# A change to a kernel

A Trainium2 kernel in raw Bass. Each change is traced through the code before it is run; then its result is given, and at the end why.

## The inputs

From the reference program:

~~~python
D_MODEL = 1024
BATCH = 1
SEQ = 256
DEPTH = 1
CHUNK = 64
N_META = 16
Q_BLOCK = 128
SB_HEADS = 8
SB_HEAD_DIM = 64
SB_WIDTH = SB_HEADS * SB_HEAD_DIM
MLA_HEADS = 8
MLA_Q_LORA = 384
MLA_KV_LORA = 256
MLA_NOPE = 64
MLA_ROPE = 32
MLA_V = 64
MLA_WIDTH = MLA_HEADS * MLA_V
ROPE_THETA = 10000.0
N_BRANCH = 2
IN_COLS = 3 * SB_WIDTH + MLA_Q_LORA + MLA_KV_LORA + MLA_ROPE + N_BRANCH * D_MODEL
D_FF = 2816
EPS = 1e-6
NEG_INF = -1e30
PAD_CHUNK_ID = 2 ** 30
N_HEADS = 8
HEAD_DIM = 64
ATTN_WIDTH = N_HEADS * HEAD_DIM
CONV_WIDTH = D_MODEL // 2
CONV_KERNEL = 31
N_EXPERTS = 32
TOP_K = 4
D_EXPERT = D_MODEL
SWIGLU_LIMIT = 7.0
SWIGLU_ALPHA = 1.702
MOE_BLOCK = 128
RMS_EPS = 1e-5
LN_EPS = 1e-5
N_MOD = 6
COL_SIZES = (CONV_WIDTH, CONV_WIDTH,
             ATTN_WIDTH, ATTN_WIDTH, ATTN_WIDTH,
             N_HEADS,
             D_MODEL, D_MODEL)
IN_COLS_2 = sum(COL_SIZES)
_drawn_inputs = setup_inputs
def setup_inputs(seed=0):
    out = dict(first_inputs(seed))
    for name, value in second_inputs(seed + 1).items():
        if name != "x":
            out[name + "_2"] = value
    return out
def setup_inputs(seed=0):
    import zlib
    import numpy as np
    out = dict(_drawn_inputs(seed))
    spreads = {}
    factors = {'ffn1_pre_g': 3.162,
     'ffn1_post_g': 4.167,
     'mix_pre_g': 2.759,
     'b_gate': 7.509,
     'q_norm_g': 8.0,
     'kv_norm_g': 8.0,
     'mix_post_g': 3.677,
     'ffn2_pre_g': 5.335,
     'ffn2_post_g': 7.506,
     'b_ada_2': 3.853,
     'norm1_g_2': 8.0,
     'conv_b_2': 55.12,
     'conv_ln_g_2': 38.978,
     'conv_ln_b_2': 64.0,
     'norm2_g_2': 3.195,
     'b_router_2': 29.313,
     'b_exp_in_2': 23.69,
     'b_exp_out_2': 64.0}
    for name, (base, spread) in spreads.items():
        noise = np.random.default_rng([zlib.crc32(name.encode()), seed]).standard_normal(out[name].shape)
        drawn = base * np.exp(spread * noise) if base else spread * noise
        out[name] = __import__('jax').numpy.asarray(drawn.astype(out[name].dtype))
    for name, factor in factors.items():
        out[name] = (out[name] * factor).astype(out[name].dtype)
    return out
~~~

## The kernel

This version passes the check below. Parts that the changes do not touch are left out, as marked.

~~~python
import concourse.bass as bass
from concourse import mybir
from concourse.alu_op_type import AluOpType as ALU
from contextlib import ExitStack
import numpy as np
P = 128
D = 1024
KD = D // P
SEQ = 256
META = 16
TOK = SEQ + META
FF = 2816
NF = FF // P
HEADS = 8
E = 32
TOPK = 4
EPS1 = 1e-6
EPS2 = 1e-5
# ... lines 19 to 24 stand in the diff
RING = 6
SLOTS = 12
SPLIT_BUFS = 3
SLOT_TOK = 64
MAX_BLOCKS = E + SEQ * TOPK // SLOT_TOK
NEG = -1e30
FFN_PIECES = NF + NF // 2
MIX1_BLOCKS = 448
# ... lines 33 to 38 left out
MIX2_AT = FFN2_AT + FFN_PIECES
# ... lines 40 to 68 left out
    at = 0
# ... lines 70 to 80 left out
    at = 0
# ... lines 82 to 89 left out
def shape_constants():
    c = np.zeros((P, NCONST), np.float32)
    def put(name, a):
        at, n = CONST[name]
# ... lines 94 to 114 left out
    sel = np.zeros((HEADS, HEADS * 128))
# ... lines 116 to 122 left out
def build(nc, xT_in, stream, ada, c_in, cols_in, const_in, w_exp_in, w_exp_out, b_exp, out):
# ... lines 124 to 127 left out
    AX = mybir.AxisListType
    PE_, ACT_, DVE_, SP_ = (ENG.PE, ENG.Activation, ENG.DVE, ENG.SP)
    ctx = ExitStack()
    with ctx:
        def sb(name, shape, dt=f32):
            return ctx.enter_context(nc.sbuf_tensor(name, shape, dt))
        def sem(name):
            return ctx.enter_context(nc.semaphore(name))
        place = [-(-nc.sbuf_base // 64) * 64]
        def at_place(name, shape, dt=f32, over=None):
            size = int(np.prod(shape[1:])) * 4
            offset = place[0] if over is None else over
            if over is None:
                place[0] += size
            return nc.alloc_sbuf_tensor_at(name, shape, dt, offset=offset), offset
# ... lines 143 to 146 left out
        ARENA = 16896
        arena, arena_at = at_place("arena", [P, ARENA])
# ... lines 149 to 160 left out
        rstd = sb("rstd", [P, TOK])
# ... lines 162 to 165 left out
        bank = [ctx.enter_context(nc.psum_tensor(f"bank{i}", [P, 512], f32)) for i in range(8)]
        def const(name, lo=0, hi=None, rows=P):
            at, n = CONST[name]
            return cst[0:rows, at + lo:at + (n if hi is None else hi)]
        def vec(name, i=0, n=1, rows=P):
            at, _ = COLS[name]
            return col[0:rows, at + i:at + i + n]
# ... lines 173 to 175 left out
            def take(self, *shape):
                n = int(np.prod(shape))
                v = self.whole[:, self.at:self.at + n]
                self.at += n
                assert self.at <= self.whole.shape[1], (self.at, self.whole.shape)
                if len(shape) == 2:
                    v = v.rearrange("p (a b) -> p a b", a=shape[0])
                if len(shape) == 3:
                    v = v.rearrange("p (a b c) -> p a b c", a=shape[0], b=shape[1])
                return v
# ... lines 186 to 196 left out
        smx = sm_area.take(2, 2)
        ssum = sm_area.take(2, 2)
# ... lines 199 to 213 left out
        BIAS_AT = ARENA - 3 * D // 2
        bias, _ = at_place("bias", [P, 3 * D], bf16, over=arena_at + BIAS_AT * 4)
# ... lines 216 to 242 left out
        a = Area(arena)
        ca = a.take(CT, SEQ + CONV_K - 1)
        conv_s = ca[:, :, 0:SEQ]
        cv = a.take(CT, SEQ)
        csg = a.take(2, SEQ)
        q2 = a.take(4, SEQ)
        k2 = a.take(4, SEQ)
        w2v = a.take(2, 512)
# ... lines 251 to 257 stand in the diff
        p2 = a.take(2, 384)
        pt2 = a.take(2, 384)
        mt2 = a.take(2, SEQ)
        x_out2 = graw2[:, 0:8, :]
# ... lines 262 to 268 stand in the diff
        a = Area(arena)
        h2n = a.take(2, D)
        acc = a.take(KD, SEQ)
        lgt = a.take(2, E)
        msk = a.take(2, E)
        S = a.take(2, SLOT_TOK)
        SG = a.take(2, 2, SLOT_TOK)
        onehot1, onehot2 = (at_place(f"onehot{i}", [P, SLOT_TOK], bf16,
                                     over=arena_at + (a.at + (i - 1) * SLOT_TOK // 2) * 4)[0] for i in (1, 2))
# ... lines 278 to 303 left out
        act_chain = sem("act_chain")
        dve_chain = sem("dve_chain")
        n_sq = sem("norm_squares")
        n_sum = sem("norm_sum")
        n_rs = sem("norm_rstd")
        n_out = sem("normed")
        x_high = sem("x_high")
# ... lines 311 to 317 stand in the diff
            for name, n in parts:
                found[name] = at
                at += n
            return found
        AT = {
            n_sq: bases(("f1_pre", 8), ("f1_post", 8), ("mix_pre", 8), ("cq", 3), ("ckv", 2), ("mix_post", 8),
                        ("f2_pre", 8), ("f2_post", 8), ("n1", 8), ("ln_var", 4), ("n2", 8), ("final", 8)),
            n_sum: bases(*((n, 1) for n in ("f1_pre", "f1_post", "mix_pre", "cq", "ckv", "mix_post", "f2_pre",
                                            "f2_post", "n1", "ln_mean", "ln_var", "n2", "final"))),
            n_out: bases(("f1_pre", 8), ("mix_pre", 8), ("cq", 3), ("ckv", 2), ("f2_pre", 8), ("n1", 8),
                         ("ln_var", 4), ("n2", 8)),
            proj: bases(("lat", 7), ("qk", 8), ("v", 1), ("uq", 8), ("ukv", 5), ("gates", 16), ("o1", 8),
# ... lines 330 to 332 left out
        AT[n_rs] = {n: v - (v > AT[n_sum]["ln_mean"]) for n, v in AT[n_sum].items() if n != "ln_mean"}
        AT[x_split] = bases(("f1_pre", KD), ("mix_pre", KD), ("f2_pre", KD), ("n1", KD), ("w2", KD))
# ... lines 335 to 347 left out
        evac = {n: sem(f"evac_{n}") for n in ("lat", "qk", "v", "uq", "ukv", "gates", "o1", "w1",
                                              "conv", "qk2", "v2", "f", "gates2", "o2", "w2")}
# ... lines 350 to 358 left out
        soft = {k: {n: sem(f"{n}_{k}") for n in ("scores", "maxed", "exped", "normed", "pt", "pt_v", "pt_a",
# ... lines 360 to 363 left out
        conv_done = sem("conv_done")
        ln_in = sem("ln_in")
        ln_sigmoid = sem("ln_sigmoid")
        conv_out = sem("conv_out")
        logf_ready = sem("logf_ready")
        logf_t = sem("logf_t")
        logf_n = sem("logf_n")
        f_sums = sem("f_sums")
        f_out = sem("f_out")
# ... lines 373 to 473 left out
        def _(pe):
            mm = nc.tensor.matmul
            pe.wait_ge(const_sem, 16)
            def norm_sum(n, tiles, width, squares=sq):
                for m in range(tiles):
                    pe.wait_ge(n_sq, AT[n_sq][n] + m + 1)
                    last = mm(bank[7][:, 0:width], const("ones"), squares[:, m, 0:width],
                              start=(m == 0), stop=(m == tiles - 1))
                last.then_inc(n_sum, 1)
# ... lines 483 to 548 left out
                def take(self, n=1):
                    p, c = self.b // BLK, (self.b % BLK) * P
                    begins = self.b % BLK == 0
                    parts = None
                    if p in ORDER:
                        b = BUF[p]
                        parts = w_hi[:, b, c:c + n * P], w_lo[:, b, c:c + n * P]
                    if begins:
                        if p in POOL_ORDER:
                            pe.wait_ge(w_split, (POOL_ORDER[p] + 1) * RESTS)
                        elif p in ORDER:
                            pe.wait_ge(w_lower, ORDER[p] + 1)
                        else:
                            pe.wait_ge(slot_in[p % RING], 16 * loads_of(p))
                    self.b += n
                    return ring[:, p % RING, c:c + n * P], parts, int(begins)
# ... lines 565 to 579 left out
            def natural(cur, n_k, parts, ready):
                for k in range(n_k):
                    w, w_parts, back = cur.take(4)
                    for n, (o, lhs) in enumerate(parts):
                        x = lhs(k)
                        flags = (k == 0, k == n_k - 1)
                        if isinstance(x, tuple):
                            begin, last = three(o, *x, *w_parts, *flags)
                        else:
                            begin = last = mm(o, x, w, start=flags[0], stop=flags[1])
                        if n == 0 and back + cur.owed:
                            begin.then_inc(freed, back + cur.owed)
                            cur.owed = 0
                last.then_inc(ready, 1)
# ... lines 594 to 608 left out
            def split_x(k, lo, hi):
                return x_hi[:, k, lo:hi], x_lo[:, k, lo:hi]
# ... lines 611 to 660 left out
            def z(h):
# ... lines 662 to 664 left out
                X, Y = bank[h % 2], bank[2 + h % 2]
                pos = (64 * j, 0)
                kk, qq = rows(sb_k[:, m, :], j), rows(sb_q[:, m, :], j)
                mm(X[:, 0:256], kk[:, META:META + P], qq, start=True, stop=False, tile_position=pos,
                   skip_group_check=True)
                mm(X[:, 256:384], kk[:, META + P:TOK], qq[:, P:SEQ], start=False, stop=False, tile_position=pos,
                   skip_group_check=True)
                mm(Y[0:META, 0:256], kk[:, 0:META], qq, start=True, stop=False, tile_position=pos,
                   skip_group_check=True).then_inc(z_ready, 1)
            def suffix(h):
                pe.wait_ge(sp_done, h + 1)
                X, Y, sp_ = bank[h % 2], bank[2 + h % 2], t_sp[:, h % 2, :]
                tri, no = const("neg_tri_ge"), const("neg_ones")
                kw = dict(start=False, skip_group_check=True)
# ... lines 679 to 685 left out
            def pv(h, v, ready, parts):
# ... lines 687 to 689 left out
                for n, (vt, n_rows, ap, lo) in enumerate(parts):
                    last = mm(o[:, lo:SEQ], v[0:n_rows, vt, 64 * h:64 * h + 64], ap,
                              start=(n == 0), stop=(n == len(parts) - 1), tile_position=pos,
                              skip_group_check=True)
# ... lines 694 to 712 left out
            def scores_mla(h):
                m, j = h // 2, h % 2
                if h >= 2:
                    pe.wait_ge(soft["mla"]["maxed"], h - 1)
                if h == 0:
                    pe.wait_ge(at_done, HEADS)
                    pe.wait_ge(roped, 2)
                Bk = bank[h % 2]
# ... lines 721 to 728 left out
                last.then_inc(soft["mla"]["scores"], 1)
            def transposes(kind, h, p, parts):
# ... lines 731 to 737 left out
                    last = nc.tensor.transpose(o, i, const("ident"))
                last.then_inc(s["pt"], 1)
# ... lines 740 to 776 left out
            out_proj("o1", lambda k: y_sb[:, k, :], lambda k: y_mla[:, k, :], lambda: pe.wait_ge(y_out, 4),
                     lambda: (pe.wait_ge(soft["mla"]["y"], 4)))
# ... lines 779 to 786 left out
            norm_sum("f2_post", KD, SEQ)
            norm_sum("n1", KD, SEQ)
            cur = Cursor(MIX2_AT)
            x2 = lambda k: split_x(k, 0, SEQ)
            four_tiles(cur, [bank[i][:, 0:SEQ] for i in range(4)], "n1", 0, SEQ, (1, 3), w_split, POOL_ORDER, RESTS)
            for m in range(2, CT):
                pe.wait_ge(evac["conv"], m - 1)
                tile(cur, bank[2 * (m % 2)][:, 0:SEQ], x2, KD)
                tile(cur, bank[2 * (m % 2) + 1][:, 0:SEQ], x2, KD, proj)
            pe.wait_ge(x_whole, KD)
            for k in range(KD):
# ... lines 798 to 837 stand in the diff
                p = p2[:, h % 2, :]
                b2 = bank[2]
                transposes("fa", h, p, ((b2[:, 0:P], p[:, 0:P]), (b2[:, P:256], p[:, P:256]),
                                        (b2[:, 256:384], p[:, 256:384])))
            def pv_fa(h):
                s = soft["fa"]
                pe.wait_ge(s["pt_v"], h + 1)
                if h % 2 == 0 and h >= 4:
# ... lines 846 to 871 stand in the diff
                tile(cur, bank[4 + m % 2][:, 0:SEQ], x2 if m else lambda k: split_x_first("w2", k, 0, SEQ), KD, proj)
            norm_sum("n2", KD, SEQ, sq_n2)
            pe.wait_ge(x_whole, 2 * KD)
            for t in range(2):
                for k in range(KD):
                    last = mm(bank[t][:, 0:E], n2_out[:, k, t * P:t * P + P], vec("w_router", k * E, E),
                              start=(k == 0), stop=(k == KD - 1))
# ... lines 879 to 890 left out
            mm(bank[6][:, 2 * E:3 * E], const("ones"), msk[:, 1, :], start=False, stop=True,
               **kw).then_inc(counted, 1)
# ... lines 893 to 902 left out
            mm(bank[0][0:1, 2 * width:2 * width + 1], nb_col[0:E, :], const("ones", 0, 1, E),
               start=False, stop=True, **kw).then_inc(table_sums, 1)
# ... lines 905 to 916 left out
                    last = nc.tensor.transpose(bank[1][:, c * P:c * P + P], xg[:, c * P:c * P + P], const("ident"))
                return last
            def first(e, ks):
                for k in ks:
                    pe.wait_ge(slot_in[k], e * 16 + (loaded[k] + 16))
                    for gu in range(2):
                        for j, pos, pr in halves:
                            c0 = gu * D + j * 512
# ... lines 925 to 943 left out
            with pe.Fori(0, n_blocks) as g:
                e = pe.value_load(block_i[0:1, bass.ds(g, 1)], min_val=0, max_val=E - 1)
                pe.wait_ge(m_oh1, g + 1)
                for gu in range(2):
                    for j, pos, pr in halves:
                        c0 = gu * D + j * 512
# ... lines 950 to 977 left out
                for k in range(KD):
# ... lines 979 to 981 left out
                    for j, pos, pr in halves:
                        c0 = (k % 2) * D + j * 512
# ... lines 984 to 995 left out
        def _(act):
            A = nc.scalar.activation
            act.dma_start(cst[:, 0:NFIRST], const_in[:, 0:NFIRST]).then_inc(const_sem, 16)
            seen = [0]
            def link(ins):
                seen[0] += 1
                ins.then_inc(act_chain, 1)
                act.wait_ge(act_chain, seen[0])
            tables = [None]
            def use(which):
                if tables[0] != which:
                    tables[0] = which
                    if isinstance(which, str):
                        act.preload_act_table_set(which)
                    else:
                        act.preload_act_table(which)
            def squares(n, tiles, src, after=None, first=0):
                for m in range(tiles):
                    if after is not None:
                        act.wait_ge(after, m + 1)
                    s = src(m)
                    A(sq[:, first + m, 0:s.shape[1]], s, ACT.Square).then_inc(n_sq, 1)
            def root(n, width, mean, eps, ps=None):
                use("natural_log_exp_and_others")
                act.wait_ge(n_sum, AT[n_sum][n] + 1)
                ps = bank[7] if ps is None else ps
                link(A(rtmp[:, 0:width], ps[:, 0:width], ACT.Ln, scale=1.0 / mean, bias=const(eps)))
                A(rstd[:, 0:width], rtmp[:, 0:width], ACT.Exp, scale=-0.5).then_inc(n_rs, 1)
            def split_piece(p, it=None):
                n = 0 if it is None else it
                act.wait_ge(slot_in[p % RING], 16 * n + 16 * loads_of(p))
                if last_user(p) is not None:
                    act.wait_ge(freed, n * RING + (RING - 1 + last_user(p) + 2))
                A(w_hi[:, BUF[p], :], ring[:, p % RING, :], ACT.Copy).then_inc(w_high, 1)
# ... lines 1030 to 1119 left out
            def gate_evac(i, which):
                act.wait_ge(proj, AT[proj][which] + i + 1)
                if which == "gates":
                    A(graw[:, i, :], bank[6 + i % 2][:, 0:SEQ], ACT.Identity,
                      bias=vec("b_gate", i)).then_inc(evac[which], 1)
# ... lines 1125 to 1132 left out
            def softplus_part(h):
                act.wait_ge(z_ready, h + 1)
                X, Y, e_ = bank[h % 2], bank[2 + h % 2], t_e[:, h % 2, :]
                A(e_[:, 0:384], X[:, 0:384], ACT.Abs)
                link(A(e_[0:META, 384:640], Y[0:META, 0:256], ACT.Abs))
                for func, kw in ((ACT.Exp, dict(scale=-1.0)), (ACT.Ln, dict(bias=const("one")))):
                    A(e_[:, 0:384], e_[:, 0:384], func, **kw)
                    kw = dict(kw, bias=const("one", rows=META)) if "bias" in kw else kw
# ... lines 1141 to 1144 left out
            def attend_exp(h):
# ... lines 1146 to 1149 left out
                X, Y, e_, t = bank[h % 2], bank[2 + h % 2], t_e[:, h % 2, :], t_a[:, h % 2, :]
# ... lines 1151 to 1153 left out
                A(t[:, 256:384], e_[:, 256:384], ACT.Exp).then_inc(at_done, 1)
# ... lines 1155 to 1174 left out
            def soft_exp(kind, h, p, split):
                s = soft[kind]
                act.wait_ge(s["maxed"], h + 1)
                pp, i = p[:, h % 2, :], h % 2
                A(pp[:, 0:split], pp[:, 0:split], ACT.Exp, bias=smx[:, i, 0:1], accum_out=ssum[:, i, 0:1])
                A(pp[:, split:], pp[:, split:], ACT.Exp, bias=smx[:, i, 1:2],
                  accum_out=ssum[:, i, 1:2]).then_inc(s["exped"], 1)
            soft_exp("mla", 0, p_sb, 144)
            for h in range(HEADS):
# ... lines 1184 to 1187 left out
                act.wait_ge(soft["mla"]["pt"], h + 1)
                if h >= 2:
                    act.wait_ge(soft["mla"]["pv"], h - 1)
                A(pt_sb[0:META, h % 2, 384:640], bank[3][0:META, 0:256], ACT.Copy)\
                    .then_inc(soft["mla"]["pt_a"], 1)
# ... lines 1193 to 1195 left out
            for m in range(KD):
                if m in (4, 6):
                    split_piece(FFN2_AT + (m - 4) // 2)
                act.wait_ge(proj, AT[proj]["w1"] + m + 1)
                b = bank[4 + m % 2][:, 0:SEQ]
                A(sq[:, m, 0:SEQ], b, ACT.Square).then_inc(n_sq, 1)
                A(mix_o[:, m, :], b, ACT.Copy).then_inc(evac["w1"], 1)
# ... lines 1203 to 1214 left out
            for m in range(KD):
                act.wait_ge(x_split, AT[x_split]["n1"] + m + 1)
# ... lines 1217 to 1219 left out
            for m in range(CT):
                if m:
                    split_piece(MIX2_AT + m + 2)
                act.wait_ge(proj, AT[proj]["conv"] + m + 1)
                if m >= 2:
                    act.wait_ge(evac["conv"], m - 1)
                A(csg[:, m % 2, :], bank[2 * (m % 2) + 1][:, 0:SEQ], ACT.Sigmoid).then_inc(conv_sig, 1)
            use("natural_log_exp_and_others")
            act.wait_ge(proj, AT[proj]["f"] + 1)
            link(A(lf[0:8, :], bank[6][0:8, 0:SEQ], ACT.Identity, bias=vec("b_forget", rows=8)))
            link(A(lft[0:8, :], lf[0:8, :], ACT.Abs))
            link(A(lft[0:8, :], lft[0:8, :], ACT.Exp, scale=-1.0))
# ... lines 1232 to 1275 stand in the diff
            open_gates("gates2", graw2, range(3, KD))
            use("natural_log_exp_and_others")
            for m in range(KD):
                if m % 2 == 0 and m:
                    split_piece(at_piece + m // 2 + 2)
                act.wait_ge(evac["o2"], m + 1)
                A(x_hi[:, m, 0:SEQ], x_out2[:, m, :], ACT.Copy).then_inc(x_high, 1)
            for m in range(KD):
                if m in (0, 2):
                    split_piece(at_piece + 6 + m // 2)
                act.wait_ge(evac["w2"], m + 1)
                A(sq_n2[:, m, :], real(res[:, m, :]), ACT.Square).then_inc(n_sq, 1)
# ... lines 1288 to 1290 left out
            for t in range(2):
                A(tope[:, t, 0:TOPK], top[:, t, 0:TOPK], ACT.Exp, bias=tops[:, t, 0:1],
                  accum_out=tops[:, t, 1:2]).then_inc(top_exp, 1)
# ... lines 1294 to 1300 left out
            A(xg, bank[7][:, :], ACT.Copy).then_inc(m_xg, 1)
            act.wait_ge(counts_ready, 1)
            n_blocks = act.value_load(count_i[0:1, E:E + 1], min_val=E, max_val=MAX_BLOCKS)
            with act.Fori(0, n_blocks) as g:
                act.wait_ge(m_gl, g + 1)
                A(eg, gl, ACT.Sigmoid, scale=1.702).then_inc(m_eg, 1)
                act.wait_ge(m_gath, g + 2)
                act.wait_ge(m_xt, g + 1)
                A(xg, bank[0][:, :], ACT.Copy).then_inc(m_xg, 1)
                act.wait_ge(m_hmt, g + 1)
                A(hmT[:, :, :, :].rearrange("p a b c -> p (a b c)"), bank[4][:, :], ACT.Copy).then_inc(m_hms, 1)
                act.wait_ge(m_xt, g + 2)
                act.wait_ge(m_comb, g * 2 + 2)
                A(ST[:, :, :].rearrange("p a b -> p (a b)"), bank[0][:, 0:256], ACT.Copy).then_inc(m_sts, 1)
                act.wait_ge(m_y, g + 1)
                A(ye, bank[5][:, :], ACT.Copy).then_inc(m_ys, 1)
            use("natural_log_exp_and_others")
            for n, m in enumerate(FIN_ORDER):
                act.wait_ge(fin_x, n + 1)
                A(sq[:, n, 0:SEQ], fin[:, m, :], ACT.Square).then_inc(n_sq, 1)
            root("final", SEQ, D, "eps2")
        @block.gpsimd
        def _(pool):
            for p in POOL_PIECES:
                pool.wait_ge(w_high, ORDER[p] + 1)
                for c in range(0, PIECE, REST_COLS):
                    nc.gpsimd.tensor_tensor(w_lo[:, BUF[p], c:c + REST_COLS], ring[:, p % RING, c:c + REST_COLS],
                                            w_hi[:, BUF[p], c:c + REST_COLS].bitcast(f32),
                                            ALU.subtract).then_inc(w_split, 1)
        @block.vector
        def _(dve):
            V = nc.vector
            seen = [0]
            def link(ins, *waits):
                seen[0] += 1
                ins.then_inc(dve_chain, 1)
                dve.wait_ge(dve_chain, seen[0])
            def mark(ins):
                seen[0] += 1
                ins.then_inc(dve_chain, 1)
            def settle():
                dve.wait_ge(dve_chain, seen[0])
            def stt(out_, in0, scalar, in1, op0, op1):
                return V.scalar_tensor_tensor(out=out_, in0=in0, scalar=scalar, in1=in1, op0=op0, op1=op1)
            def ts(out_, in0, s1, s2, op0, op1=None):
                if op1 is None:
                    return V.tensor_scalar(out_, in0, s1, None, op0)
                return V.tensor_scalar(out_, in0, s1, s2, op0, op1)
            tt = V.tensor_tensor
# ... lines 1350 to 1361 left out
            def normed(n, tiles, src, gain, dst, then=lambda m: None):
                dve.wait_ge(n_rs, AT[n_rs][n] + 1)
                for m in range(tiles):
                    s = src(m)
                    stt(dst(m), s, gain(m), rstd[:, 0:s.shape[1]], ALU.mult, ALU.mult).then_inc(n_out, 1)
# ... lines 1367 to 1369 left out
            def residual(n, src, gain, into, upd):
                dve.wait_ge(n_rs, AT[n_rs][n] + 1)
                at = seen[0]
                def add(m):
# ... lines 1374 to 1392 left out
            def ada_tile(n):
# ... lines 1394 to 1396 left out
                V.tensor_tensor_reduce(out=ada_t, in0=ada_w[:, n % 2, :], in1=c_all, scale=1.0, scalar=0.0,
                                       op0=ALU.mult, op1=ALU.add,
                                       accum_out=mod[:, n:n + 1]).then_inc(ada_used, 1)
# ... lines 1400 to 1462 left out
            tt(uq[:, 4:6, :], uq[:, 4:6, :], uq[:, 6:8, :], ALU.add).then_inc(roped, 1)
            def softplus(h):
                dve.wait_ge(e_done, h + 1)
                X, Y = bank[h % 2], bank[2 + h % 2]
# ... lines 1467 to 1471 left out
                tt(s[:, 256:384], s[:, 256:384], const("strict"), ALU.mult).then_inc(sp_done, 1)
            def cap_diagonal(h):
                dve.wait_ge(la_ready, h + 1)
                X, e_ = bank[h % 2], t_e[:, h % 2, :]
                tt(e_[:, 0:128], X[:, 0:128], const("cap"), ALU.min)
                tt(e_[:, 256:384], X[:, 256:384], const("cap"), ALU.min).then_inc(cap_done, 1)
# ... lines 1478 to 1484 left out
            def soft_norm(kind, h, p, split):
                s = soft[kind]
                dve.wait_ge(s["exped"], h + 1)
# ... lines 1488 to 1490 left out
                ts(pp[:, split:], pp[:, split:], srec[:, i, 1:2], None, ALU.mult).then_inc(s["normed"], 1)
            def soft_max(kind, h, p, split):
                pp, i = p[:, h % 2, :], h % 2
                mark(V.reduce_max(smx[:, i, 0:1], pp[:, 0:split], AX.X))
                mark(V.reduce_max(smx[:, i, 1:2], pp[:, split:], AX.X))
                settle()
                ts(smx[:, i, :], smx[:, i, :], -1.0, None, ALU.mult).then_inc(soft[kind]["maxed"], 1)
            def mla_scores(h):
                dve.wait_ge(soft["mla"]["scores"], h + 1)
                if h >= 2:
                    dve.wait_ge(soft["mla"]["pt"], h - 1)
# ... lines 1502 to 1504 left out
            dve.wait_ge(av_done, HEADS)
            mla_scores(0)
            for h in range(HEADS):
# ... lines 1508 to 1510 left out
                dve.wait_ge(soft["mla"]["pt"], h + 1)
                if h >= 2:
                    dve.wait_ge(soft["mla"]["pv"], h - 1)
                V.tensor_copy(pt_sb[:, h % 2, 0:384], bank[2][:, 0:384]).then_inc(soft["mla"]["pt_v"], 1)
                if h % 2 == 0 and 8 + h <= 12:
                    rest(MIX1_GATES[(8 + h) // 2 + 1])
            def gated(n, gr, tmp, to, then=lambda m: None):
                for m in range(KD):
                    dve.wait_ge(proj, AT[proj][n] + m + 1)
# ... lines 1520 to 1526 left out
                    tt(to[:, m, 0:SEQ], tmp[:, 0, :], tmp[:, 1, :], ALU.add).then_inc(evac[n], 1)
# ... lines 1528 to 1536 left out
            normed("f2_pre", KD, lambda m: real(res[:, m, :]), lambda m: vec("f2_pre", m),
                   lambda m: x_all[:, m, 0:SEQ], lower("f2_pre", x_all, SEQ, META))
            dve.wait_ge(c_silu, 2)
            ffn(1, FFN2_AT, SEQ)
            dve.wait_ge(ada_used, ADA_TILES)
            link(tt(mod, mod, vec("b_ada", 0, 48), ALU.add))
            link(ts(g1s, mod[:, 8:16], 1.0, None, ALU.add))
            link(ts(g2s, mod[:, 32:40], 1.0, None, ALU.add))
            mark(tt(g1s, g1s, vec("n1_g", 0, 8), ALU.mult))
            mark(tt(g2s, g2s, vec("n2_g", 0, 8), ALU.mult))
            residual("f2_post", lambda m: nrm[:, m, 0:SEQ], lambda m: half_f2[:, m:m + 1],
# ... lines 1548 to 1553 stand in the diff
                    ALU.add, ALU.subtract).then_inc(x_split, 1)
            normed("n1", KD, lambda m: real(res[:, m, :]), lambda m: g1s[:, m:m + 1], lambda m: x_mix2[:, m, :],
                   shifted_lower)
            for m in range(CT):
                dve.wait_ge(conv_sig, m + 1)
                tt(ca[:, m, CONV_K - 1:], bank[2 * (m % 2)][:, 0:SEQ], csg[:, m % 2, :], ALU.mult)\
                    .then_inc(evac["conv"], 1)
# ... lines 1561 to 1567 stand in the diff
                        return
                    m, k = taps.pop(0)
# ... lines 1570 to 1621 stand in the diff
                r = real(res[:, m, :])
                stt(r, bank[4 + m % 2][:, 0:SEQ], mod[:, 16 + m:17 + m], r, ALU.mult, ALU.add)\
                    .then_inc(evac["w2"], 1)
            dve.wait_ge(evac["w2"], KD)
            normed("n2", KD, lambda m: real(res[:, m, :]), lambda m: g2s[:, m:m + 1],
                   lambda m: n2_out[:, m, :])
            mark(V.memset(acc, 0.0))
            mark(V.memset(ye, 0.0))
            mark(V.memset(ST, 0.0))
# ... lines 1631 to 1696 left out
            def where(g):
                e_ = dve.value_load(block_i[0:1, bass.ds(g, 1)], min_val=0, max_val=E - 1)
                b_ = dve.value_load(block_i[0:1, bass.ds(g + width, 1)], min_val=0, max_val=3)
# ... lines 1700 to 1707 left out
                return V.tensor_scalar(to[0:3 * E, :], const("ones", 0, SLOT_TOK, 3 * E),
                                       cst[0:3 * E, bass.ds(e_ + CONST["eye3"][0], 1)], None, ALU.mult)
# ... lines 1710 to 1717 left out
            V.tensor_scalar(onehot1[0:3 * E, :], const("ones", 0, SLOT_TOK, 3 * E), const("eye3", 0, 1, 3 * E), None,
                            ALU.mult).then_inc(m_oh1, 1)
# ... lines 1720 to 1792 left out
    at = np.cumsum([0, 512, 512, 512, 384, 256, 32, 2048])
# ... lines 1794 to 1806 left out
    at = np.cumsum([0, 512, 512, 512, 512, 512, 8, 1024, 1024])
# ... lines 1808 to 1847 left out
~~~

## The check

Each version is built for the chip and then run in the instruction-level simulator with its race detector on. The run must end, and the outputs must be finite and agree with the reference within bounds. A version can fail by a data race, a semaphore race, a deadlock, NaN or inf, wrong values, a read of memory that it has not written, or a refusal by the build. The simulator fills memory that was never written with NaN and refuses most reads of bytes that still belong to an earlier tile.

## Change 1, to the kernel above

~~~diff
--- before.py
+++ after.py
@@ -19,6 +19,9 @@
 MLA_SCALE = 96 ** -0.5
 CONV_K = 31
 THIRD = 4
+LN_HEAD = 5
+EARLY_TAPS = 70
+TAPS_PER_HEAD = 14
 CT = 4
 PIECE = 2048
 BLK = 16
@@ -251,7 +254,6 @@
         lf = a.take(SEQ)
         lft = a.take(SEQ)
         lfn = a.take(2, HEADS)
-        fcum = a.take(2, HEADS)
         neg_f = a.take(SEQ)
         x_mix2 = arena[:, a.at:a.at + KD * SEQ].rearrange("p (a b) -> p a b", a=KD)
         graw2 = a.take(16, SEQ)
@@ -262,7 +264,12 @@
         sq_n2 = graw2[:, 8:16, :]
         o_hi, _ = at_place("o_hi", [P, 8, SEQ], f32r, over=arena_at + a.at * 4)
         o_lo, _ = at_place("o_lo", [P, 8, SEQ], f32r, over=arena_at + (CT * (SEQ + CONV_K - 1) + 6 * SEQ) * 4)
-        assert a.at + 8 * SEQ <= BIAS_AT and CT == 4
+        sq_ln = conv_s
+        conv_acc = [bank[3][:, m % 2 * SEQ:m % 2 * SEQ + SEQ] for m in range(CT)]
+        masks_at = a.at + 8 * SEQ
+        ident_b, causal_b = (at_place(f"mask_{n}", [P, P], bf16, over=arena_at + (masks_at + i * P // 2) * 4)[0]
+                             for i, n in enumerate(("ident", "causal")))
+        assert masks_at + P <= BIAS_AT and CT == 4
         dead = CONST["cap"][0]
         y2 = cst[:, dead:dead + 4 * SEQ].rearrange("p (a b) -> p a b", a=4)
         assert dead + 4 * SEQ <= CONST["sel"][0]
@@ -311,7 +318,9 @@
         x_split = sem("x_split")
         x_whole = sem("x_whole")
         o_high = sem("o_high")
-        o_split = sem("o_split")
+        o_split = sem("o_split_attention")
+        conv_split = sem("o_split_conv")
+        masks_ready = sem("masks_ready")
         proj = sem("projected")
         def bases(*parts):
             at, found = 0, {}
@@ -798,40 +807,41 @@
                 last = mm(bank[6][0:HEADS, 0:SEQ], vec("w_f", k * HEADS, HEADS), x_mix2[:, k, :],
                           start=(k == 0), stop=(k == KD - 1))
             last.then_inc(proj, 1)
+            kw = dict(skip_group_check=True)
             for i in range(8):
                 if i >= 2:
                     pe.wait_ge(evac["qk2"], i - 1)
                 tile(cur, bank[4 + i % 2][:, 0:SEQ], x2, KD, proj)
-            pe.wait_ge(evac["conv"], CT)
-            natural(cur, KD, [(bank[t][:, :], lambda k, t=t: split_x(k, t * P, t * P + P)) for t in range(2)],
-                    proj)
-            pe.wait_ge(logf_ready, 1)
-            for t in range(2):
-                last = nc.tensor.transpose(bank[2][:, t * 8:t * 8 + 8], lf[0:8, t * P:t * P + P],
-                                           const("ident", 0, 8, 8))
-            last.then_inc(logf_t, 1)
+                if i == 3:
+                    pe.wait_ge(evac["conv"], CT)
+                    pe.wait_ge(logf_ready, 1)
+                    for t in range(2):
+                        last = nc.tensor.transpose(bank[2][:, t * 8:t * 8 + 8], lf[0:8, t * P:t * P + P],
+                                                   const("ident", 0, 8, 8))
+                    last.then_inc(logf_t, 1)
             pe.wait_ge(logf_n, 1)
-            kw = dict(skip_group_check=True)
-            mm(bank[3][:, 0:8], const("tri_le"), lfn[:, 0, :], start=True, stop=False, **kw)
-            mm(bank[3][:, 8:16], const("ones"), lfn[:, 0, :], start=False, stop=False, **kw)
-            mm(bank[3][:, 8:16], const("tri_le"), lfn[:, 1, :], start=False, stop=True, **kw)
             mm(bank[2][0:8, 256:384], lfn[:, 0, :], const("tri_le"), start=True, stop=False, **kw)
             mm(bank[2][0:8, 384:512], lfn[:, 0, :], const("ones"), start=False, stop=False, **kw)
             mm(bank[2][0:8, 384:512], lfn[:, 1, :], const("tri_le"), start=False, stop=True,
                **kw).then_inc(f_sums, 1)
+            natural(cur, KD, [(bank[t][:, :], lambda k, t=t: split_x(k, t * P, t * P + P)) for t in range(2)],
+                    proj)
             pe.wait_ge(evac["qk2"], 8)
             pe.wait_ge(evac["v2"], 2)
-            pe.wait_ge(f_out, 2)
+            pe.wait_ge(f_out, 1)
+            pe.wait_ge(masks_ready, 2)
             def scores_fa(h):
                 m, j = h // 2, h % 2
                 if h >= 2:
-                    pe.wait_ge(soft["fa"]["maxed"], h - 1)
+                    pe.wait_ge(soft["fa"]["exped"], h - 1)
                 Bk = bank[h % 2]
                 q_, k_ = rows(q2[:, m, :], j), rows(k2[:, m, :], j)
                 for t, (c0, n) in enumerate(((0, P), (P, SEQ))):
                     mm(Bk[:, c0:c0 + n], q_[:, t * P:t * P + P], k_[:, 0:n], start=True, stop=False,
                        tile_position=(64 * j, 0), skip_group_check=True)
-                    last = mm(Bk[:, c0:c0 + n], const("sel", h * P, h * P + P, HEADS), neg_f[0:8, 0:n],
+                    mm(Bk[:, c0:c0 + n], const("sel", h * P, h * P + P, HEADS), neg_f[0:8, 0:n],
+                       start=False, stop=False, skip_group_check=True)
+                    last = mm(Bk[:, c0 + n - P:c0 + n], ident_b[:, :], causal_b[:, :],
                               start=False, stop=True, skip_group_check=True)
                 last.then_inc(soft["fa"]["scores"], 1)
             def pt_fa(h):
@@ -846,26 +856,34 @@
                     pe.wait_ge(s["y"], h // 2 - 1)
                 t = pt2[:, h % 2, :]
                 pv(h, w2v, s["pv"], ((0, P, t[:, 0:256], 0), (1, P, t[:, 256:384], P)))
-            pe.wait_ge(evac["f"], 1)
+            def conv_mean():
+                for m in range(CT):
+                    pe.wait_ge(conv_done, m + 1)
+                    last = mm(bank[3][:, 0:SEQ], const("ones"), cv[:, m, :], start=(m == 0), stop=(m == CT - 1))
+                last.then_inc(n_sum, 1)
+            def conv_variance():
+                for m in range(CT):
+                    pe.wait_ge(n_sq, AT[n_sq]["ln_var"] + m + 1)
+                    last = mm(bank[3][:, SEQ:2 * SEQ], const("ones"), sq_ln[:, m, :], start=(m == 0),
+                              stop=(m == CT - 1))
+                last.then_inc(n_sum, 1)
             scores_fa(0)
             for h in range(HEADS):
                 if h + 1 < HEADS:
                     scores_fa(h + 1)
                 gate_tile(2 * h, "gates2")
+                if h == LN_HEAD:
+                    conv_mean()
+                if h == LN_HEAD + 1:
+                    conv_variance()
                 gate_tile(2 * h + 1, "gates2")
                 pt_fa(h)
                 if h:
                     pv_fa(h - 1)
             pv_fa(HEADS - 1)
-            pe.wait_ge(soft["fa"]["y"], 3)
-            for m in range(CT):
-                pe.wait_ge(conv_done, m + 1)
-                last = mm(bank[4][:, 0:SEQ], const("ones"), cv[:, m, :], start=(m == 0), stop=(m == CT - 1))
-            last.then_inc(n_sum, 1)
             pe.wait_ge(evac["gates2"], 16)
-            norm_sum("ln_var", CT, SEQ)
             out_proj("o2", lambda k: (o_hi[:, k, :], o_lo[:, k, :]), lambda k: (o_hi[:, 4 + k, :], o_lo[:, 4 + k, :]),
-                     lambda: pe.wait_ge(o_split, 8), lambda: None)
+                     lambda: pe.wait_ge(conv_split, CT), lambda: pe.wait_ge(o_split, 4))
             for m in range(KD):
                 if m >= 2:
                     pe.wait_ge(evac["w2"], m - 1)
@@ -1232,44 +1250,60 @@
             A(lft[0:8, :], lft[0:8, :], ACT.Ln, bias=const("one", rows=8)).then_inc(evac["f"], 1)
             for i in range(8):
                 two_ahead(i, MIX2_AT + CT, DENSE)
+                if i == 4:
+                    act.wait_ge(logf_t, 1)
+                    A(lfn[:, :, :].rearrange("p a b -> p (a b)"), bank[2][:, 0:16], ACT.Copy).then_inc(logf_n, 1)
                 act.wait_ge(proj, AT[proj]["qk2"] + i + 1)
                 b = bank[4 + i % 2][:, 0:SEQ]
                 if i < 4:
                     A(q2[:, i, :], b, ACT.Copy, scale=0.125).then_inc(evac["qk2"], 1)
                 else:
                     A(k2[:, i - 4, :], b, ACT.Copy).then_inc(evac["qk2"], 1)
+            act.wait_ge(f_sums, 1)
+            A(neg_f[0:8, :], bank[2][0:8, 256:512], ACT.Copy, scale=-1.0).then_inc(f_out, 1)
             for p in range(2):
                 split_piece(MIX2_AT + CT + 6 + p)
             act.wait_ge(proj, AT[proj]["v2"] + 1)
             for t in range(2):
                 A(w2v[:, t, :], bank[t][:, :], ACT.Copy).then_inc(evac["v2"], 1)
-            act.wait_ge(logf_t, 1)
-            A(lfn[:, :, :].rearrange("p a b -> p (a b)"), bank[2][:, 0:16], ACT.Copy).then_inc(logf_n, 1)
-            act.wait_ge(f_sums, 1)
-            A(fcum[:, :, :].rearrange("p a b -> p (a b)"), bank[3][:, 0:16], ACT.Copy).then_inc(f_out, 1)
-            A(neg_f[0:8, :], bank[2][0:8, 256:512], ACT.Copy, scale=-1.0).then_inc(f_out, 1)
-            soft_exp("fa", 0, p2, P)
+            def exp_fa(h):
+                act.wait_ge(soft["fa"]["maxed"], 2 * (h + 1))
+                if h >= 2:
+                    act.wait_ge(soft["fa"]["pt"], h - 1)
+                b_, i = bank[h % 2], h % 2
+                A(p2[:, i, 0:P], b_[:, 0:P], ACT.Exp, bias=smx[:, i, 0:1], accum_out=ssum[:, i, 0:1])
+                A(p2[:, i, P:384], b_[:, P:384], ACT.Exp, bias=smx[:, i, 1:2],
+                  accum_out=ssum[:, i, 1:2]).then_inc(soft["fa"]["exped"], 1)
+            def high_conv():
+                for m in range(CT):
+                    act.wait_ge(conv_out, m + 1)
+                    A(o_hi[:, m, :], cv[:, m, :], ACT.Copy).then_inc(o_high, 1)
+            exp_fa(0)
             for h in range(HEADS):
                 if h + 1 < HEADS:
-                    soft_exp("fa", h + 1, p2, P)
+                    exp_fa(h + 1)
+                else:
+                    use(ACT.Sigmoid)
+                    for m in range(CT):
+                        act.wait_ge(n_out, AT[n_out]["ln_var"] + m + 1)
+                        A(conv_s[:, m, :], cv[:, m, :], ACT.Sigmoid).then_inc(ln_sigmoid, 1)
+                split_piece(MIX2_AT + CT + 6 + h + 2)
                 gate_evac(2 * h, "gates2")
+                if h == LN_HEAD:
+                    for m in range(CT):
+                        act.wait_ge(ln_in, m + 1)
+                        A(sq_ln[:, m, :], cv[:, m, :], ACT.Square).then_inc(n_sq, 1)
+                if h == LN_HEAD + 1:
+                    root("ln_var", SEQ, 512, "eps2", bank[3][:, SEQ:2 * SEQ])
+                if h == HEADS - 1:
+                    high_conv()
                 gate_evac(2 * h + 1, "gates2")
                 act.wait_ge(soft["fa"]["pt"], h + 1)
                 if h >= 2:
                     act.wait_ge(soft["fa"]["pv"], h - 1)
                 A(pt2[:, h % 2, :], bank[2][:, 0:384], ACT.Copy).then_inc(soft["fa"]["pt_v"], 1)
-                split_piece(MIX2_AT + CT + 6 + h + 2)
                 y_evac(h - 1, y2, soft["fa"]["pv"], soft["fa"]["y"], o_hi)
             y_evac(HEADS - 1, y2, soft["fa"]["pv"], soft["fa"]["y"], o_hi)
-            squares("ln_var", CT, lambda m: cv[:, m, :], ln_in)
-            root("ln_var", SEQ, 512, "eps2")
-            use(ACT.Sigmoid)
-            for m in range(CT):
-                act.wait_ge(n_out, AT[n_out]["ln_var"] + m + 1)
-                A(conv_s[:, m, :], cv[:, m, :], ACT.Sigmoid).then_inc(ln_sigmoid, 1)
-            for m in range(CT):
-                act.wait_ge(conv_out, m + 1)
-                A(o_hi[:, m, :], cv[:, m, :], ACT.Copy).then_inc(o_high, 1)
             at_piece = MIX2_AT + CT + 6 + HEADS
             open_gates("gates2", graw2, range(0, 3))
             split_piece(at_piece + 2)
@@ -1548,6 +1582,8 @@
                      lambda m: real(res[:, m, :]), updated["f2"])
             dve.wait_ge(updated["f2"], KD)
             mark(V.memset(ca[:, :, 0:CONV_K - 1], 0.0))
+            V.tensor_copy(ident_b[:, :], const("ident")).then_inc(masks_ready, 1)
+            V.tensor_copy(causal_b[:, :], const("causal")).then_inc(masks_ready, 1)
             def shifted_lower(m):
                 dve.wait_ge(x_high, AT[x_split]["n1"] + m + 1)
                 stt(x_lo[:, m, 0:SEQ], x_mix2[:, m, :], mod[:, m:m + 1], x_hi[:, m, 0:SEQ].bitcast(f32),
@@ -1561,7 +1597,8 @@
             dve.wait_ge(evac["f"], 1)
             stt(lf[0:8, :], lf[0:8, :], 0.0, lft[0:8, :], ALU.min, ALU.subtract).then_inc(logf_ready, 1)
             dve.wait_ge(evac["conv"], CT)
-            taps = [(m, k) for m in range(CT) for k in range(CONV_K)]
+            taps = [(m, k) for pair in ((0, 1), (2, 3)) for k in range(CONV_K) for m in pair]
+            tap_end = {}
             def conv_taps(n):
                 for _ in range(n):
                     if not taps:
@@ -1570,52 +1607,59 @@
                     w = vec("conv_w", m * CONV_K + k)
                     x = ca[:, m, k:k + SEQ]
                     if k == 0:
-                        link(ts(cv[:, m, :], x, w, vec("conv_b", m), ALU.mult, ALU.add))
-                    elif k < CONV_K - 1:
-                        link(stt(cv[:, m, :], x, w, cv[:, m, :], ALU.mult, ALU.add))
+                        if m >= 2:
+                            dve.wait_ge(conv_done, m - 1)
+                        mark(ts(conv_acc[m], x, w, vec("conv_b", m), ALU.mult, ALU.add))
                     else:
-                        stt(cv[:, m, :], x, w, cv[:, m, :], ALU.mult, ALU.add).then_inc(conv_done, 1)
-            conv_taps(40)
-            def fa_scores(h):
+                        dve.wait_ge(dve_chain, tap_end[m])
+                        if k < CONV_K - 1:
+                            mark(stt(conv_acc[m], x, w, conv_acc[m], ALU.mult, ALU.add))
+                        else:
+                            stt(cv[:, m, :], x, w, conv_acc[m], ALU.mult, ALU.add).then_inc(conv_done, 1)
+                    tap_end[m] = seen[0]
+            conv_taps(EARLY_TAPS)
+            def fa_max(h):
                 dve.wait_ge(soft["fa"]["scores"], h + 1)
-                if h >= 2:
-                    dve.wait_ge(soft["fa"]["pt"], h - 1)
-                p, b_ = p2[:, h % 2, :], bank[h % 2]
-                mark(stt(p[:, 0:P], b_[:, 0:P], fcum[:, 0, h:h + 1], const("causal"), ALU.add, ALU.add))
-                mark(ts(p[:, P:256], b_[:, P:256], fcum[:, 1, h:h + 1], None, ALU.add))
-                mark(stt(p[:, 256:384], b_[:, 256:384], fcum[:, 1, h:h + 1], const("causal"), ALU.add, ALU.add))
-                settle()
-                soft_max("fa", h, p2, P)
-            fa_scores(0)
+                b_, i = bank[h % 2], h % 2
+                V.reduce_max(smx[:, i, 0:1], b_[:, 0:P], AX.X, negate=True).then_inc(soft["fa"]["maxed"], 1)
+                V.reduce_max(smx[:, i, 1:2], b_[:, P:384], AX.X, negate=True).then_inc(soft["fa"]["maxed"], 1)
+            def centre_conv():
+                dve.wait_ge(conv_done, CT)
+                dve.wait_ge(n_sum, AT[n_sum]["ln_mean"] + 1)
+                for m in range(CT):
+                    stt(cv[:, m, :], bank[3][:, 0:SEQ], -1.0 / 512, cv[:, m, :], ALU.mult, ALU.add)                        .then_inc(ln_in, 1)
+            def scale_conv():
+                dve.wait_ge(n_rs, AT[n_rs]["ln_var"] + 1)
+                dve.wait_ge(ln_in, CT)
+                at = seen[0]
+                for m in range(CT):
+                    mark(tt(cv[:, m, :], cv[:, m, :], rstd[:, 0:SEQ], ALU.mult))
+                for m in range(CT):
+                    dve.wait_ge(dve_chain, at + m + 1)
+                    ts(cv[:, m, :], cv[:, m, :], vec("ln_g", m), vec("ln_b", m), ALU.mult, ALU.add)                        .then_inc(n_out, 1)
+            def silu_conv():
+                for m in range(CT):
+                    dve.wait_ge(ln_sigmoid, m + 1)
+                    tt(cv[:, m, :], cv[:, m, :], conv_s[:, m, :], ALU.mult).then_inc(conv_out, 1)
+                for m in range(CT):
+                    dve.wait_ge(o_high, m + 1)
+                    tt(o_lo[:, m, :], cv[:, m, :], o_hi[:, m, :].bitcast(f32), ALU.subtract).then_inc(conv_split, 1)
+            def lower_y(m):
+                dve.wait_ge(soft["fa"]["y"], m + 1)
+                tt(o_lo[:, 4 + m, :], y2[:, m, :], o_hi[:, 4 + m, :].bitcast(f32), ALU.subtract).then_inc(o_split, 1)
+            fa_max(0)
             for h in range(HEADS):
                 soft_norm("fa", h, p2, P)
                 if h + 1 < HEADS:
-                    fa_scores(h + 1)
-                conv_taps(11)
-            conv_taps(len(taps))
-            dve.wait_ge(conv_done, CT)
+                    fa_max(h + 1)
+                conv_taps(TAPS_PER_HEAD if h < LN_HEAD - 1 else len(taps))
+                if h == LN_HEAD:
+                    centre_conv()
+                if h == LN_HEAD + 1:
+                    scale_conv()
+            silu_conv()
             for m in range(4):
-                dve.wait_ge(soft["fa"]["y"], m + 1)
-                tt(o_lo[:, 4 + m, :], y2[:, m, :], o_hi[:, 4 + m, :].bitcast(f32), ALU.subtract)\
-                    .then_inc(o_split, 1)
-            dve.wait_ge(n_sum, AT[n_sum]["ln_mean"] + 1)
-            for m in range(CT):
-                stt(cv[:, m, :], bank[4][:, 0:SEQ], -1.0 / 512, cv[:, m, :], ALU.mult, ALU.add).then_inc(ln_in, 1)
-            dve.wait_ge(n_rs, AT[n_rs]["ln_var"] + 1)
-            dve.wait_ge(ln_in, CT)
-            at = seen[0]
-            for m in range(CT):
-                mark(tt(cv[:, m, :], cv[:, m, :], rstd[:, 0:SEQ], ALU.mult))
-            for m in range(CT):
-                dve.wait_ge(dve_chain, at + m + 1)
-                ts(cv[:, m, :], cv[:, m, :], vec("ln_g", m), vec("ln_b", m), ALU.mult, ALU.add)\
-                    .then_inc(n_out, 1)
-            for m in range(CT):
-                dve.wait_ge(ln_sigmoid, m + 1)
-                tt(cv[:, m, :], cv[:, m, :], conv_s[:, m, :], ALU.mult).then_inc(conv_out, 1)
-            for m in range(CT):
-                dve.wait_ge(o_high, m + 1)
-                tt(o_lo[:, m, :], cv[:, m, :], o_hi[:, m, :].bitcast(f32), ALU.subtract).then_inc(o_split, 1)
+                lower_y(m)
             gated("o2", graw2, mt2, x_out2, lower("w2", x_out2, SEQ))
             for m in range(KD):
                 dve.wait_ge(proj, AT[proj]["w2"] + m + 1)
~~~

### Trace

**1. The hunks.**
- Constants: `LN_HEAD = 5`, `EARLY_TAPS = 70`, `TAPS_PER_HEAD = 14`.
- `fcum` is dropped, so later `take` offsets move down 16 words.
- New names: `sq_ln` (alias of `conv_s`), `conv_acc` (halves of `bank[3]`), bf16 `ident_b` and `causal_b` after `o_hi`.
- New semaphores `conv_split`, `masks_ready`; `o_split` now counts attention only.
- PE: `lf` transposes move to `i == 3`; prefix sums precede `natural`; `bank[3]` sums go; the `f_out` wait becomes 1.
- `scores_fa`: waits on `exped`, adds a mask matmul.
- PE head loop: `conv_mean`, `conv_variance` into `bank[3]`; `evac["f"]` and `y >= 3` waits removed; `out_proj` waits changed.
- ACT: `lfn` copy at `i == 4`, `neg_f` earlier, `exp_fa` reads PSUM; squares, `root`, sigmoids, `high_conv` enter the head loop.
- DVE: mask copies.
- DVE: taps interleaved in pairs into `conv_acc`; `fa_max` on PSUM; layer-norm pieces in the head loop.

**2. Space.** `ca` 4×286 = 1144, `cv` 1024, `csg` 512, `q2`, `k2`, `w2v` 3072, `lf`, `lft` 512, `lfn` 16, `neg_f` 256: 6536. `graw2` 4096, `p2`, `pt2` 1536, `mt2` 512: 12680. `masks_at` = 14728, and 14856 ≤ `BIAS_AT` = 15360. `o_lo` starts at 1144 + 1536 = 2680, exactly `q2` then `k2`; that offset did not move.

**3. Masks.** DVE writes both after `dve.wait_ge(updated["f2"], KD)`; PE reads after `pe.wait_ge(masks_ready, 2)`. Which earlier layout used words 14728 to 14855 is left out.

**4. `bank[2]` and `bank[3]` before the heads.** PE transposes after `evac["conv"] >= 4`, so DVE's reads of `bank[2]` are finished. ACT copies `lfn` after `logf_t`; PE's sums wait `logf_n`; ACT reads after `f_sums`; PE waits `f_out >= 1`, and one increment exists. Can `i == 3` block? `logf_ready` needs `evac["f"]`, which ACT raises before its qk2 loop. The dropped `evac["f"]` wait is thereby implied. DVE's first tap writes `bank[3]` after `evac["conv"] >= 4`, each increment behind `conv_sig`, so ACT's sigmoid reads of `bank[3]` are complete.

**5. Scores.** t = 0 writes columns 0:128 with `start=True`, then adds `sel` and mask. t = 1 starts again on 128:384; the Trainium skill, "PSUM — Partial Sum Buffer", says this clears bits, not data, and group 0 is already complete. The mask lands on 256:384. `fcum` was a per-row constant, to which softmax is invariant. `scores_fa(h)` waits `exped >= h-1`, after both readers of that bank: ACT waited `maxed >= 2(h+1)` before reading. DVE reads `bank[(h+1)%2]` only after ACT has read `bank[h%2]`.

**6. `smx`, `ssum`, `p2`.** `fa_max(h+1)` follows `soft_norm(h)`, which waited `exped >= h+1`, so exp(h-1) has released that `smx` slot. `exp_fa(h)` waits `pt >= h-1` before overwriting `p2`. The head of `transposes` is left out.

**7. Taps.** 124 taps; pair (0,1) is taps 0 to 61. Tap 60 (m=0, k=30) and 61 raise `conv_done` to 2. Tap 62 (m=2, k=0) waits `conv_done >= 1`, tap 63 waits 2: the accumulator halves are released. Each k > 0 waits `tap_end[m]`, its own previous mark. After 70 early taps 54 remain: 14, 14, 14, 12 over h = 0..3. `conv_done` reaches 4 at h = 3. `conv_mean` waits `m + 1` per tile, so its first matmul writes `bank[3]` on `conv_done >= 1` alone. Is it ordered after taps 122, 123? PE has passed `scores_fa(6)`, waiting `exped >= 5`, hence `maxed >= 10` from `fa_max(4)`, issued in DVE's h = 3 before those last taps. `pt_fa(4)` precedes `conv_mean`; `normed(4)` is raised by DVE after the taps, and the wait on it sits in the omitted lines.

**8. `bank[3]` in the layer norm.** `centre_conv` reads 0:256 after `ln_mean`; `conv_variance` writes 256:512 after `n_sq`, and its first matmul needs only square 0, hence `ln_in >= 1`. It runs at PE's h = 6, after `scores_fa(7)`, which waits `exped >= 6` only. `pt_fa(5)` rests on `normed(5)`, raised before `centre_conv`. So the printed waits order that matmul after DVE's read for m = 0 only. `gate_tile(12)` precedes it; if it waits on `evac["gates2"]` for tile 10, ACT raised that before the squares. DVE's reads for m = 1..3 of `bank[3][:, 0:256]` and PE's write to `bank[3][:, 256:512]` therefore share a bank unordered. The Trainium skill, "PSUM — Partial Sum Buffer", counts disjoint columns of one bank and quadrant as a collision. Correction on one point: `pv_fa(4)` waits `pt_v >= 5`, raised in ACT's h = 4, before the squares; it closes nothing. This is a possible bank conflict.

**9. Cycle test, h = 5.** DVE `centre_conv` needs `conv_mean`, behind `scores_fa(6)` and `gate_tile(10)`. DVE issued `fa_max(6)` first, so ACT runs `exp_fa(6)`, evacuates 10, then waits `ln_in`. PE reaches `conv_mean` without those squares. `split_piece` now precedes the evacuations; its `freed` target depends on omitted tables.

**10. Cycle test, h = 6 and 7.** PE: `scores_fa(7)`, gate 12, `conv_variance` (squares from ACT's h = 5). ACT: `exp_fa(7)`, needing `fa_max(7)`, issued before `scale_conv`; then `root`; DVE scales. ACT's h = 7 waits `n_out`, supplied. `high_conv` waits `conv_out`; DVE runs `soft_norm(7)`, then `silu_conv`. No cycle in the printed lines. Semaphore bases keep their order: `ln_var` squares still follow n1's eight.

**11. `conv_s` reuse.** Squares overwrite `ca` after `ln_in`, behind `conv_done >= 4`. Sigmoids overwrite `sq_ln` after `n_out`, behind `root` and the variance sum. `o_lo[:, 0:4]` overwrites `q2` after `fa_max(7)` saw `scores >= 8`. `rstd` was last read by `normed("n1")`, far upstream.

**12. Activation table.** At h = 7 ACT selects Sigmoid; only Copy, and `gate_evac`, follow. The gates2 branch is left out.

**13. Accumulation onto stale bits.** `conv_mean` and `conv_variance` both begin with `start=True`, so DVE's tap data is overwritten.

**14. Is `bank[3]` otherwise free?** The `fa` transposes use `bank[2]`. `gate_tile` uses 6 and 7 by the printed evacuation. The bank `o` of `pv` is left out.

**15. Weighing.** Space, counts, values and cycles close. One printed access pair stays open: `conv_variance`'s first matmul against `centre_conv`'s reads for m = 1..3 in `bank[3]`, with only `n_sq >= base + 1` between them. The bytes are disjoint, and PE must first pass `pt_fa(5)`, gates 11 and 12, whose omitted waits (gate 11 is evacuated after all four squares, but gate 12 plausibly needs only 10) may not close it. `scores_fa(7)` needs exp(5) only. By the bank rule nothing printed orders the pair, so the forecast is a PSUM bank conflict, with a pass next if the detector judges by bytes.

Verdict before the run: it fails with a data race (chance of passing: 42 in 100).

### Result

The version failed with a data race.

~~~text
PsumBankConflict: PSUM bank conflict (core 0): PE WRITE(bank3) and the earlier DVE READ(bank3) both use PSUM bank 3, partitions 0-31, and nothing orders them: the earlier instruction is DVE instruction #754 and engine PE is only synchronized with DVE instructions through #751.
Prior Instruction I-8771 : DVE TensorScalarPtr out=[dt.float32@arena_53_set+1912:[[16896, 128], [1, 256]]] in=[dt.float32@bank3_set:[[512, 128], [1, 256]], -0.001953125, dt.float32@arena_53_set+1912:[[16896, 128], [1, 256]]] op0=AluOpType.mult reverse0=False op1=AluOpType.add reverse1=False apply_transpose=False is_tensor_scalar_addr=False is_scalar_tensor_tensor=True is_tensor_tensor_scan=False negate_second_output=False  update:S[ln_in]++1
Current Instruction I-5175 :  PE Matmult wait:S[norm_squares]>=62 out=[dt.float32@bank3_set+256:[[512, 128], [1, 256]]] in=[dt.float32@arena_53_set:[[16896, 128], [1, 256]], dt.float32@cst_set:[[3299, 128], [1, 128]]] start_tensor_calc=True stop_tensor_calc=False tile_size=(128, 128) tile_position=(0, 0) 
~~~

## Trying a fix

Step 8 found this. PE's `norm_squares` wait of 62 is base 61 plus 1, covering only `centre_conv` tile 0, DVE #751. DVE #754, tile 3, still reads `bank[3]`. `conv_variance` needs `ln_in >= CT` before its first write.

~~~diff
--- before.py
+++ after.py
@@ -863,4 +863,5 @@
                 last.then_inc(n_sum, 1)
             def conv_variance():
+                pe.wait_ge(ln_in, CT)
                 for m in range(CT):
                     pe.wait_ge(n_sq, AT[n_sq]["ln_var"] + m + 1)
~~~

All four `centre_conv` reads raise `ln_in`, so PE's first variance write now follows each of them. No cycle is added: the last square already needs `ln_in >= 4`, and `ln_in` receives only four increments. No space changes. The remaining risk is a fault hidden behind this one, likely in the omitted banks of `out_proj`, whose first half no longer waits for the last `y_evac`, or in the omitted `gates2` evacuation. Chance of passing: 66 in 100.

The patched version passed the check.

The run confirms that no reported fault lay behind this one: the risks guessed for the left-out lines of `out_proj` and the `gates2` evacuation did not show. The patched version was not run on a chip. The wait cures the fault. It gives up the overlap of the first variance matmuls with the centring of later tiles. Waiting for all four squares before the first matmul would also serve. So would another bank for the variance, if every use of it by another engine is ordered against these matmuls and against the read in `root`.

## Why change 1 failed

The Trainium skill, "PSUM — Partial Sum Buffer", has two engines kept apart per bank and quadrant, disjoint columns included. The kernel before change 1 kept the mean in `bank[4]` and the variance in `bank[7]` through `norm_sum`, so the per-tile waits were enough there. By that page, an overlap on a chip raises `PSUM_COLLISION` and can corrupt the colliding reads; whether the timing overlaps is not run.

The trace in hindsight. The forecast was right, and step 8 decided it with the true pair. The run settles the doubt of steps 8 and 15: the omitted waits of `gate_tile` and `pt_fa` do not close the pair, and the detector judges by bank.

Step 7 questioned `conv_mean` against the last taps and rested on the omitted wait in `transposes`. The patched version leaves those lines unchanged and the simulator reported nothing. Steps 3, 6, 9, 12 and 14 also rested on left-out lines.

To carry over. When a change puts two results into one PSUM bank on the same partition quadrants, check that each access to one by one engine is ordered against each access to the other by another engine, in either direction. Here the per-tile wait chain ordered the first write after the first tile's read only.
